# Two-layer joint-sequence transformer with four attention branches and gated merging

A Trainium2 kernel in Tile, and a series of changes to it. Each change is traced through the code, then its result is given.

Each layer normalises a 512-token and a 256-token stream, runs four attention branches (differential, MLA, GQA and sliding-window), merges them through tanh gates and ends in a feed-forward block. Matrix operands are split into a high and a low F32R part, and TensorE sums their products in one-bank PSUM tiles of the tags `d`, `s` and `pv`; `tr` takes transposes. The work is written as Python generators: `segment` interleaves `g_scores` of the next head with `g_plain` or `g_soft` of the present one and pulls projections and gates in between as fills. Branch outputs and gates go through DRAM tiles `od` and `gd` and are read back for the merge. Tile derives the waits that the data needs from the traced accesses, and each tag's `bufs` bounds how many of its tiles are alive.

## The inputs

The reference program's inputs, by name, type and shape:

~~~text
x: float32 [1, 512, 1024]
c: float32 [1, 1024]
ctx: float32 [1, 256, 1024]
c_ctx: float32 [1024]
w_mod: float32 [2, 1024, 6144]
b_mod: float32 [2, 6144]
w_in: float32 [2, 1024, 7712]
diff_lambda: float32 [2, 4, 64]
diff_subln: float32 [2, 128]
mla_q_norm: float32 [2, 256]
mla_kv_norm: float32 [2, 256]
mla_w_uq: float32 [2, 256, 768]
mla_w_ukv: float32 [2, 256, 1024]
gqa_q_norm: float32 [2, 64]
gqa_k_norm: float32 [2, 64]
swa_sink: float32 [2, 8]
w_branch: float32 [2, 4, 512, 1024]
w_out: float32 [2, 1024, 1024]
ffn_w_up: float32 [2, 1024, 5632]
ffn_conv_w: float32 [2, 3, 5632]
ffn_conv_b: float32 [2, 5632]
ffn_w_down: float32 [2, 2816, 1024]
final_norm: float32 [1024]
~~~

## The kernel

This version passes the check below. Parts that the changes do not touch are left out, as marked.

~~~python
import math
from contextlib import ExitStack
import numpy as np
import concourse.bass as bass
from concourse import mybir
from concourse.masks import make_identity
P = 128
NX, NC_, NT = 512, 256, 768
DM = 1024
KD = DM // P
FF = 2816
KF = FF // P
NUP = 2 * KF
EPS = 1e-6
NEG = -1e30
F32 = mybir.dt.float32
F32R = mybir.dt.float32r
AF = mybir.ActivationFunctionType
ALU = mybir.AluOpType
AX = mybir.AxisListType.X
PSUM = bass.MemoryType.PSUM
DRAM = bass.MemoryType.DRAM
SM_BMOD, SM_CONV, SM_SUBLN, SM_QN, SM_KVN, SM_GQ, SM_GK, SM_SINK, SM_N = (
    0, 48, 224, 225, 227, 229, 230, 231, 239)
PJ_BQ, PJ_CKV, PJ_KR, PJ_AQ, PJ_AK, PJ_CQ, PJ_CK, PJ_DQ, PJ_DK, PJ_G = (
    0, 2, 4, 5, 9, 13, 17, 18, 22, 23)
WN = 512
X_CHUNK = [(0, NX)]
ALL_CHUNKS = [(0, NX), (NX, NC_)]
class Ctx:
    pass
def _body(tc, io, dump):
# ... lines 33 to 35 left out
    def nm(s):
        cnt[0] += 1
        return f"{s}_{cnt[0]}"
    def pool(name, side, bufs=1):
        return es_.enter_context(tc.tile_pool(name=nm(name), bufs=bufs, side=side, reuse_waits="tile"))
    class Pool:
        def __init__(self, name, side, space=None):
# ... lines 43 to 48 left out
            self.p = self.ctx.enter_context(tc.tile_pool(**kw))
        def tile(self, shape, dt, tag, bufs=1):
            return self.p.tile(shape, dt, tag=tag, name=nm(tag), bufs=bufs)
        def close(self):
            self.ctx.close()
# ... lines 54 to 58 left out
    def ps_tile(tag, bufs=2):
        return psum.tile([P, 512], F32, tag, bufs)
    ident = glob.tile([P, P], F32, "ident")
    make_identity(nc, ident)
    mhalf = glob.tile([P, 16], F32, "mhalf")
    nc.vector.memset(mhalf, -0.5)
    def stt(out, in0, scalar, in1, op0, op1):
        nc.vector.scalar_tensor_tensor(out=out, in0=in0, scalar=scalar, in1=in1, op0=op0, op1=op1)
    def v_add(out, a, b):
        stt(out, a, 1.0, b, ALU.mult, ALU.add)
    def v_mul(out, a, b):
        stt(out, a, 1.0, b, ALU.mult, ALU.mult)
    def v_sub(out, a, b):
        stt(out, a, 1.0, b, ALU.mult, ALU.subtract)
    def v_max(out, a, b):
        stt(out, a, 1.0, b, ALU.mult, ALU.max)
    def split(hi, lo, src):
        nc.scalar.copy(hi, src)
        v_sub(lo, src, hi.bitcast(F32))
    def load_w(src):
        n = src.shape[-1]
        out = []
        for c0 in range(0, n, WN):
            w = min(WN, n - c0)
            raw = glob.tile([P, WN], F32, "wraw", 3)
            nc.sync.dma_start(raw[:, :w], src[:, c0:c0 + w])
            hi = glob.tile([P, WN], F32R, "whi", 4)
            lo = glob.tile([P, WN], F32R, "wlo", 4)
            split(hi[:, :w], lo[:, :w], raw[:, :w])
            for i in range(0, w, P):
                out.append((hi[:, i:i + P], lo[:, i:i + P]))
        return out
# ... lines 91 to 112 left out
    def bcast(m, n, pool=None, tag=None):
        nb = n // P
        if pool is not None:
            ex = pool.tile([P, NT], F32, tag, 1)
            nc.vector.tensor_copy(ex[:, :n].rearrange("p (a d) -> p a d", d=64),
                                  m.unsqueeze(2).to_broadcast([P, 2 * nb, 64]))
        outs = []
        for b0 in range(0, nb, 4):
            w = min(4, nb - b0)
            ps = ps_tile("tr")
            for j in range(w):
                c = b0 + j
                src = m[:, c:c + 1].to_broadcast([P, P]) if pool is None else ex[:, c * P:(c + 1) * P]
                nc.tensor.transpose(ps[:, j * P:(j + 1) * P], src, ident)
            outs.append((ps, b0 * P, w * P))
        return outs
    def tiny(n=12):
        return glob.tile([P, 12], F32, "tiny", 16)[:, :n]
    def rsqrt_mean(ss, n, dim):
        a = tiny(n)
        nc.vector.tensor_scalar(out=a, in0=ss, scalar1=1.0 / dim, scalar2=EPS, op0=ALU.mult, op1=ALU.add)
        r = tiny(n)
        nc.gpsimd.tensor_tensor(out=r, in0=a, in1=mhalf[:, :n], op=ALU.pow)
        return r
    csil = glob.tile([P, 16], F32, "csil")
    craw = glob.tile([P, 16], F32, "craw")
# ... lines 139 to 143 left out
    for l in range(2):
        s = glob.tile([P, SM_N], F32, f"small{l}")
        nc.sync.dma_start(s, io[f"small{l}"])
        smalls.append(s)
        modx.append(glob.tile([P, 48], F32, f"modx{l}"))
        modc.append(glob.tile([P, 48], F32, f"modc{l}"))
    def g_mod(l, j, with_ctx, pl):
        who = [(0, modx[l])] + ([(8, modc[l])] if with_ctx else [])
        pend = None
        for hf in range(2):
            c0 = j * DM + hf * 512
            accs = [pl.tile([P, 512], F32, "macc", 4) for _ in who]
            for k in range(KD):
                w = pl.tile([P, WN], F32, "wmraw", 4)
# ... lines 158 to 168 left out
            def pend(accs=accs, b=b):
                for (_, dst), acc in zip(who, accs):
                    colreduce(acc, 512, ALU.add, dst[:, b:b + 4])
                    stt(dst[:, b:b + 4], dst[:, b:b + 4], 1.0 if j in (1, 4) else 0.0,
                        smalls[l][:, SM_BMOD + b:SM_BMOD + b + 4], ALU.add, ALU.add)
# ... lines 174 to 176 left out
    def norm_mod(xt, chunks, l, jsh, jsc, hp, tmp):
        n = sum(c[1] for c in chunks)
        acc = tmp.tile([P, NT], F32, "nacc")
        for f in range(KD):
            if f == 0:
                nc.scalar.square(acc[:, :n], xt[f][:, :n])
            else:
                sq = tmp.tile([P, NT], F32, "nsq", 2)
# ... lines 185 to 191 left out
        for f in range(KD):
            t = tmp.tile([P, NT], F32, "nt", 2)
            h = hp.tile([P, NT], F32R, f"hh{f}")
            lo = hp.tile([P, NT], F32R, f"hl{f}")
            for (o, w), (ps, _, _) in zip(chunks, rb):
# ... lines 197 to 202 left out
                stt(lo[:, s], t[:, s], sh, h[:, s].bitcast(F32), ALU.add, ALU.subtract)
            hh.append(h)
            hl.append(lo)
        return hh, hl
    xd = None
    xcur = None
    xpool = None
    for l in range(2):
        last = l == 1
        qch = X_CHUNK if last else ALL_CHUNKS
        TQ = NX if last else NT
        NB = TQ // P
# ... lines 215 to 217 left out
        if l == 0:
            xpool = Pool("x", "right")
            xcur = []
            for f in range(KD):
                t = xpool.tile([P, NT], F32, f"x{f}")
                nc.sync.dma_start(t, io["xT"][f])
                xcur.append(t)
            mod0 = Pool("mod0", "right")
            for j in (1, 0):
                for _ in g_mod(0, j, True, mod0):
                    pass
            mod0.close()
            xd = [io["xT"][f] for f in range(KD)]
        else:
            xd = []
            for f in range(KD):
                d = dr.tile([P, NX], F32, f"xd{f}")
                nc.sync.dma_start(d, xcur[f][:, :NX])
                xd.append(d)
        tmp = Pool("ntmp", "right")
        hh, hl = norm_mod(xcur, ALL_CHUNKS, l, 0, 1, hp, tmp)
        tmp.close()
        xpool.close()
        dump(f"h{l}", hh[0].bitcast(F32))
        od = [[dr.tile([P, NT], F32, f"od{l}_{k}_{t}") for t in range(4)] for k in range(4)]
        gd = [dr.tile([P, NT], F32, f"gd{l}_{t}") for t in range(32)]
        ap = Pool("attn", "right")
        wp_ = io[f"wp{l}"]
        kvb = 3
        nt = 7 if not last else 6
        def cost(nk, chunks):
            return nk * 3 * sum(max(0.107, c[1] / 2400.0) for c in chunks)
        def g_dense(ws, rh, rl, chunks, evac):
            nk = len(ws)
            for (o, n) in chunks:
                ps = ps_tile("d")
                acc = 0.0
                for k, (wh, wl) in enumerate(ws):
                    mm(ps[:, :n], wh, rh[k][:, o:o + n], start=k == 0, stop=False)
                    mm(ps[:, :n], wh, rl[k][:, o:o + n], start=False, stop=False)
                    mm(ps[:, :n], wl, rh[k][:, o:o + n], start=False, stop=k == nk - 1)
                    acc += 3 * n / 2400.0
                    if acc > 0.9 and k < nk - 1:
                        yield acc
                        acc = 0.0
                evac(ps, o, n)
                yield acc
        def g_gate(t):
            ws = load_w(wp_[PJ_G + t])
            g = ap.tile([P, NT], F32, "gt", 1)
            yield from g_dense(ws, hh, hl, qch, lambda ps, o, n: nc.scalar.activation(
                g[:, o:o + n], ps[:, :n], AF.Tanh, scale=0.5))
            nc.sync.dma_start(gd[t][:, :TQ], g[:, :TQ])
        if not last:
            GQ = dict(m0=8, me=5, mo=10, da=16, db=16, dv=8, dc=16, ge=5, go=12, se=4, so=11)
        else:
            GQ = dict(m0=5, me=4, mo=8, da=10, db=10, dv=5, dc=10, ge=4, go=8, se=3, so=8)
        gates = [(g_gate(t), cost(KD, qch)) for t in range(32)]
        debt = [0.0]
        def gate_items(us):
            out = []
            debt[0] += us
            while gates and debt[0] > 0.5 * gates[0][1]:
                debt[0] -= gates[0][1]
                out.append(gates.pop(0))
            return out
        def stacks(src, o, n, dA, dB):
            s = slice(o, o + n)
            nc.scalar.copy(dA[0:64, s], src[0:64, :n])
            nc.scalar.copy(dB[64:128, s], src[64:128, :n])
            v_sub(dA[64:128, s], src[0:64, :n], dA[0:64, s].bitcast(F32))
            v_sub(dB[0:64, s], src[64:128, :n], dB[64:128, s].bitcast(F32))
        def swap_halves(k1):
            k2 = ap.tile([P, NT], F32R, "k2", kvb)
            nc.sync.dma_start(k2[0:64].bitcast(F32), k1[64:128].bitcast(F32))
            nc.sync.dma_start(k2[64:128].bitcast(F32), k1[0:64].bitcast(F32))
            return k2
        def tables(which):
            cs = []
            for e in range(2):
                t = ap.tile([P, NX], F32, f"tab{e}")
                nc.sync.dma_start(t, io["tabs"][which * 2 + e])
                cs.append(t)
            return cs
        def rope(raw, tab, dst):
            sw = ap.tile([P, NX], F32, "sw", 1)
            nc.sync.dma_start(sw[0:P:2], raw[1:P:2])
            nc.sync.dma_start(sw[1:P:2], raw[0:P:2])
            nc.gpsimd.tensor_tensor(out=raw, in0=raw, in1=tab[0], op=ALU.mult)
            nc.gpsimd.tensor_tensor(out=sw, in0=sw, in1=tab[1], op=ALU.mult)
            v_add(dst, raw, sw)
        def g_roped(ws, rh, rl, chunks, tab, done):
            raw = ap.tile([P, NX], F32, "raw", 1)
            t = ap.tile([P, NT], F32, "rt", 1)
            def evac(ps, o, n):
                nc.scalar.copy(raw if o == 0 else t[:, o:o + n], ps[:, :n])
                if o == 0:
                    rope(raw, tab, t[:, :NX])
            yield from g_dense(ws, rh, rl, chunks, evac)
            done(t)
        def normed_items(ws_fn, chunks, tab, gain, gp, done):
            n = sum(c[1] for c in chunks)
            st = {}
            def main():
                raw = ap.tile([P, NX], F32, "raw", 1)
                t = ap.tile([P, NT], F32, "rt", 1)
                sq = gp.tile([P, NT], F32, "nsq", 1)
                st["t"], st["sq"] = t, sq
                def evac(ps, o, w):
                    nc.scalar.square(sq[:, o:o + w], ps[:, :w])
                    nc.scalar.activation(raw if o == 0 else t[:, o:o + w], ps[:, :w], AF.Copy, scale=gain)
                    if o == 0:
                        rope(raw, tab, t[:, :NX])
                yield from g_dense(ws_fn(), hh, hl, chunks, evac)
            def post1():
                ss = tiny(2 * n // P)
                colreduce(st["sq"], n, ALU.add, ss, groups=2)
                st["r"] = rsqrt_mean(ss, 2 * n // P, 64)
                yield 0.7
            def post2():
                t = st["t"]
                for (ps, o, w) in bcast(st["r"], n, ap, "ex"):
                    v_mul(t[:, o:o + w], t[:, o:o + w], ps[:, :w])
                done(t)
                yield 0.7
            return (main(), cost(KD, chunks)), (post1(), 0.7), (post2(), 0.7)
        def q_pair(t, n, out):
            dA = ap.tile([P, NT], F32R, "qs", 4)
            dB = ap.tile([P, NT], F32R, "qs", 4)
            stacks(t[:, :n], 0, n, dA, dB)
            out[:] = [dA, dB]
        def k_pair(t, out):
            dA = ap.tile([P, NT], F32R, "k1", kvb)
            dB = ap.tile([P, NT], F32R, "k1", kvb)
            stacks(t, 0, NT, dA, dB)
            out[:] = [(dA, swap_halves(dA)), (dB, swap_halves(dB))]
        def load_wv(src):
            n = src.shape[-1]
            out = []
            for c0 in range(0, n, WN):
                raw = glob.tile([P, WN], F32, "wraw", 3)
                nc.sync.dma_start(raw, src[:, c0:c0 + WN])
                hi = glob.tile([P, WN], F32R, "whi", 4)
                lo = glob.tile([P, WN], F32R, "wlo", 4)
# ... lines 362 to 365 left out
        def g_v(src, rh, rl, nk, nh, out):
            V = ap.tile([P, 6, 512], F32R, "V", 1)
            out[:] = [V]
            wv = load_wv(src)
            for t in range(6):
# ... lines 371 to 383 left out
                yield min(nk, 4) * 3 * 0.107
        def v_item(src, rh, rl, nk, nh, out):
            return g_v(src, rh, rl, nk, nh, out), 6 * nk * 3 * 0.107
        def g_scores(u):
            qs, (k1, k2) = u["q"](), u["k"]()
            extra = u["extra"]() if "extra" in u else None
            swa = u.get("swa")
            spool, sbufs = u.get("spool", (ap, 10))
            chunks = []
            mx = ap.tile([P, NT], F32, "mx", 2)
            cc = None
            if not last:
                ps = ps_tile("s")
                for a in range(2):
                    ks = slice(NX + a * P, NX + (a + 1) * P)
                    oo = ps[:, a * NC_:(a + 1) * NC_]
                    mm(oo, k1[:, ks], qs[:, NX:NT], start=True, stop=False)
                    mm(oo, k2[:, ks], qs[:, NX:NT], start=False, stop=extra is None)
                    if extra is not None:
                        mm(oo, extra[1][:, ks], extra[0][:, NX:NT], start=False, stop=True)
                cc = spool.tile([P, NX], F32, "S", sbufs)
                nc.scalar.copy(cc, ps)
                v_max(mx[:, NX:NT], cc[:, :NC_], cc[:, NC_:])
                yield
            for i, kt in enumerate((4, 5, 0, 1, 2, 3)):
                q0, q1 = 0, NX
                if swa is not None and kt < 4:
                    q0, q1 = max(0, (kt - 1) * P), min(NX, (kt + 2) * P)
                n = q1 - q0
                ps = ps_tile("s")
                ks = slice(kt * P, (kt + 1) * P)
                mm(ps[:, :n], k1[:, ks], qs[:, q0:q1], start=True, stop=False)
                mm(ps[:, :n], k2[:, ks], qs[:, q0:q1], start=False, stop=extra is None)
                if extra is not None:
                    mm(ps[:, :n], extra[1][:, ks], extra[0][:, q0:q1], start=False, stop=True)
                S = spool.tile([P, NX], F32, "S", sbufs)
                if swa is not None and kt < 4:
                    b0 = P if kt == 0 else 0
                    v_add(S[:, :n], ps[:, :n], swa[:, b0:b0 + n])
                else:
                    nc.scalar.copy(S[:, :n], ps[:, :n])
                if i == 1:
                    v_max(mx[:, :NX], chunks[0][0], S)
                elif i > 1:
                    v_max(mx[:, q0:q1], mx[:, q0:q1], S[:, :n])
                chunks.append((S, kt, q0, n))
                yield
            u["chunks"], u["cc"] = chunks, cc
            m = tiny(NB)
            colreduce(mx, TQ, ALU.max, m)
            if "sink" in u:
                m2 = tiny(NB)
                nc.vector.tensor_scalar(out=m2, in0=m, scalar1=u["sink"][0], scalar2=None, op0=ALU.max)
                m = m2
            u["m"] = m
            yield 2
            mb = ap.tile([P, NT], F32, "mb", 2)
            for (ps, o, w) in bcast(m, TQ):
                nc.scalar.copy(mb[:, o:o + w], ps[:, :w])
            u["mb"] = mb
            yield
        def p_add(out, a, b):
            nc.gpsimd.tensor_tensor(out=out, in0=a, in1=b, op=ALU.add)
# ... lines 447 to 467 left out
        def sums(u, es, s_out):
            colreduce(es, TQ, ALU.add, s_out)
            if "sink" in u:
                e = tiny(NB)
                nc.scalar.activation(e, u["m"], AF.Exp, bias=u["sink"][1], scale=-u["scale"])
                v_add(s_out, s_out, e)
        def p_split(S, n):
            ph = ap.tile([P, NX], F32R, "ph", 2)
            pl = ap.tile([P, NX], F32R, "pl", 2)
            split(ph[:, :n], pl[:, :n], S[:, :n])
            return ph, pl
        def pv_cc(u, outs, lhs):
# ... lines 480 to 482 left out
            for a in range(2):
                ops = lhs(4 + a, ph, pl)
                for e, (w, p) in enumerate(ops):
                    mm(oc[:, :NC_], w, p[:, a * NC_:(a + 1) * NC_], start=a == 0 and e == 0,
                       stop=a == 1 and e == len(ops) - 1)
            outs[1] = oc
        def pv_chunk(u, outs, lhs, i):
            S, kt, q0, n = u["chunks"][i]
            if i == 0:
                outs[0] = ps_tile("pv")
            ph, pl = p_split(S, n)
            ops = lhs(kt, ph, pl)
            nl = len(u["chunks"])
            for e, (w, p) in enumerate(ops):
                mm(outs[0][:, q0:q0 + n], w, p[:, :n], start=i == 0 and e == 0,
                   stop=i == nl - 1 and e == len(ops) - 1)
        def spill_o(ot, k, t):
            nc.sync.dma_start(od[k][t][:, :TQ], ot[:, :TQ])
        def g_plain(u):
            pr = u["pair"]
            e, vh = u["e"], u["vh"]
            V = u["V"]()
            if e == 0:
                pr["ot"] = ap.tile([P, NT], F32, "ot", 2)
                pr["sp"] = tiny(2 * NB).rearrange("p (a b) -> p a b", b=2)
            ot, sp = pr["ot"], pr["sp"]
            es = ap.tile([P, NT], F32, "mx", 2)
            outs = {}
            def lhs(kt, ph, pl):
                w = V[:, kt, vh * P:(vh + 1) * P]
                return (w, ph), (w, pl)
            a, b = (0, 64) if e == 0 else (64, 0)
            def halves(ci):
                o, n = qch[ci]
                tm = ap.tile([P, NX], F32, "tm", 1)
                nc.scalar.copy(tm[a:a + 64, :n], outs[ci][b:b + 64, :n])
                v_add(ot[a:a + 64, o:o + n], outs[ci][a:a + 64, :n], tm[a:a + 64, :n])
            if u["cc"] is not None:
                exp_cc(u, es)
                pv_cc(u, outs, lhs)
                halves(1)
                yield
            for i in range(len(u["chunks"])):
                exp_chunk(u, es, i)
                pv_chunk(u, outs, lhs, i)
                yield
            halves(0)
            sums(u, es, sp[:, :, e])
            yield
            if e == 1:
                r = tiny(2 * NB)
                nc.vector.reciprocal(r, sp.rearrange("p a b -> p (a b)"))
                for (ps, o, w) in bcast(r, TQ, ap, "ex"):
                    v_mul(ot[:, o:o + w], ot[:, o:o + w], ps[:, :w])
                spill_o(ot, pr["k"], pr["t"])
                yield 0.5
        WA, WP, WS, WC = nt + 4, nt + 1.5, 0.3 * nt + 1.5, nt + 7
        def segment(streams, fill=(), front=()):
            q = [list(f) for f in fill]
            total = sum(f[1] for f in q)
            wt = sum(x[2] for x in streams)
            st = {"done": 0.0, "w": 0.0}
            live = [[g, lead] for g, lead, _ in streams]
            def pull(target):
                while q and st["done"] < target:
                    c = next(q[0][0], None)
                    if c is None:
                        q.pop(0)
                    else:
                        st["done"] += c
            def step(x, fills=True):
                w = next(x[0], "end")
                if w == "end":
                    live.remove(x)
                    return
                st["w"] += 1 if w is None else w
                if fills:
                    pull(total * st["w"] / wt)
            for f, _ in front:
                acc = 0.0
                for c in f:
                    acc += c
                    if acc > 2.0 and live and live[0][1] == 0:
                        acc = 0.0
                        step(live[0], False)
            i = 0
            while live:
                for x in list(live):
                    if i >= x[1]:
                        step(x)
                i += 1
            pull(1e9)
        mp = Pool("mla", "right")
        tab32 = tables(1)
        def run_all(*items):
            for g, _ in items:
                for _ in g:
                    pass
        def lora(idx, gain0):
# ... lines 582 to 584 left out
            hs = [mp.tile([P, NT], F32R, f"lh{idx}_{i}") for i in range(2)]
            ls = [mp.tile([P, NT], F32R, f"ll{idx}_{i}") for i in range(2)]
            st = {}
            def main():
                for i in range(2):
                    raw = ap.tile([P, NT], F32, "ot" if idx == PJ_BQ else "mx", 2)
                    raws.append(raw)
                    yield from g_dense(load_w(wp_[idx + i]), hh, hl, chunks,
                                       lambda ps, o, w: nc.scalar.copy(raw[:, o:o + w], ps[:, :w]))
                sq = ap.tile([P, NT], F32, "ex", 1)
                nc.scalar.square(sq[:, :n], raws[0][:, :n])
                sq2 = ap.tile([P, NT], F32, "mb", 2)
                nc.scalar.square(sq2[:, :n], raws[1][:, :n])
                v_add(sq[:, :n], sq[:, :n], sq2[:, :n])
                st["sq"] = sq
            def post():
                ss = tiny(n // P)
                colreduce(st["sq"], n, ALU.add, ss)
                r = rsqrt_mean(ss, n // P, 256)
                rb = bcast(r, n)
                for i in range(2):
                    for (ps, o, w) in rb:
# ... lines 607 to 611 left out
        kr = mp.tile([P, NT], F32R, "kr")
        def kr_done(t):
            krh = mp.tile([P, NT], F32R, "qrh")
            nc.scalar.copy(krh, t)
            nc.scalar.copy(kr[0:64], t[0:64])
            v_sub(kr[64:128], t[64:128], krh[64:128].bitcast(F32))
        (kvh, kvl), lm, lp = lora(PJ_CKV, SM_KVN)
        (qh, ql), lm2, lp2 = lora(PJ_BQ, SM_QN)
        Vm = [[], []]
        run_all(lm, lm2, lp, (g_roped(load_w(wp_[PJ_KR]), hh, hl, ALL_CHUNKS, tab32, kr_done), 0), lp2,
                v_item(io[f"wlv{l}"][0], kvh, kvl, 2, 4, Vm[0]))
        mla_scale = 96.0 ** -0.5
        qrs = {}
        def mla_rope_item(hg):
            def done(t):
                qrh = mp.tile([P, NT], F32R, "qrh")
                qrl = mp.tile([P, NT], F32R, "qrl")
                split(qrh[:, :TQ], qrl[:, :TQ], t[:, :TQ])
                qrs[hg] = (qrh, qrl)
            def g():
                yield from g_roped(load_w(io[f"wlr{l}"][hg]), qh, ql, qch, tab32, done)
            return g(), cost(2, qch)
        def mla_qr(h):
            src2 = qrs[h // 4]
            hq = (h % 4) * 32
            qr = mp.tile([P, NT], F32R, "qr", 2)
# ... lines 638 to 642 left out
        def mla_prep(pr):
            def g():
                wq = load_w(io[f"wln{l}"][pr])
                qs = [ap.tile([P, NT], F32R, "qs", 4) for _ in range(2)]
                yield from g_dense(wq[0:2], qh, ql, qch, lambda ps, o, n: stacks(ps, o, n, qs[0], qs[1]))
                ks = [ap.tile([P, NT], F32R, "k1", kvb) for _ in range(2)]
                yield from g_dense(wq[2:4], kvh, kvl, ALL_CHUNKS,
                                   lambda ps, o, n: stacks(ps, o, n, ks[0], ks[1]))
                for e in range(2):
                    mq[0][pr * 2 + e] = qs[e]
                    mq[1][pr * 2 + e] = (ks[e], swap_halves(ks[e]))
                    mq[2][pr * 2 + e] = mla_qr(pr * 2 + e)
            return g(), cost(2, qch) + cost(2, ALL_CHUNKS)
        def plain_units(k, qf, kf, vf, vhf, scale, **extra):
            us = []
            pr = None
            for h in range(8):
                if h % 2 == 0:
                    pr = dict(k=k, t=h // 2)
                u = dict(q=qf(h), k=kf(h), V=vf(h), vh=vhf(h), scale=scale, e=h % 2, pair=pr)
                for key, fn in extra.items():
                    u[key] = fn(h)
                us.append(u)
            return us
        mu = plain_units(1, lambda h: (lambda: mq[0][h]), lambda h: (lambda: mq[1][h]),
                         lambda h: (lambda: Vm[h // 4][0]), lambda h: h % 4, mla_scale,
                         extra=lambda h: (lambda: (mq[2][h], kr)))
        run_all(mla_rope_item(0), mla_prep(0))
        segment([(g_scores(mu[0]), 0, WA)], gate_items(GQ["m0"]))
        for h in range(8):
            A = [(g_scores(mu[h + 1]), 0, WA)] if h < 7 else []
            front = [v_item(io[f"wlv{l}"][1], kvh, kvl, 2, 4, Vm[1])] if h == 4 else []
            fill = []
            if h % 2 == 0 and h < 6:
                if h == 2:
                    fill.append(mla_rope_item(1))
                fill.append(mla_prep(h // 2 + 1))
                fill += gate_items(GQ["me"])
            elif h < 7:
                fill += gate_items(GQ["mo"])
            dq = [[], []]
            if h == 7:
                tab64 = tables(0)
                fill.append((g_roped(load_w(wp_[PJ_AK]), hh, hl, ALL_CHUNKS, tab64, lambda t: k_pair(t, dq[1])),
                             cost(KD, ALL_CHUNKS)))
                fill.append((g_roped(load_w(wp_[PJ_AQ]), hh, hl, qch, tab64, lambda t: q_pair(t, TQ, dq[0])),
                             cost(KD, qch)))
            segment(A + [(g_plain(mu[h]), 1 if A else 0, WP)], fill, front)
        mp.close()
        dp = Pool("diff", "right")
        lam = dp.tile([P, 8], F32, "lam")
        lt = dp.tile([P, 128], F32, "lamt")
        lraw = dp.tile([P, 256], F32, "lamr")
        nc.sync.dma_start(lraw, io[f"lam{l}"])
        lv = lraw.rearrange("p (a b d) -> p a b d", a=2, b=2)
        lt3 = lt.rearrange("p (a d) -> p a d", a=2)
        v_mul(lt3, lv[:, :, 0, :], lv[:, :, 1, :])
        nc.vector.tensor_reduce(out=lam[:, 0:2], in_=lt3, op=ALU.add, axis=AX)
        nc.scalar.activation(lam[:, 2:4], lam[:, 0:2], AF.Exp)
        stt(lam[:, 4:5], lam[:, 2:3], float(lam_init), lam[:, 3:4], ALU.add, ALU.subtract)
        nc.vector.tensor_scalar(out=lam[:, 5:6], in0=sm[:, SM_SUBLN:SM_SUBLN + 1], scalar1=1.0 - lam_init,
                                scalar2=0.0, op0=ALU.mult, op1=ALU.add)
        dqs = {0: dq}
        Vd = [[], []]
        def diff_prep(h):
            d = dqs.setdefault(h, [[], []])
            def gk():
                yield from g_roped(load_w(wp_[PJ_AK + h]), hh, hl, ALL_CHUNKS, tab64, lambda t: k_pair(t, d[1]))
            def gq():
                yield from g_roped(load_w(wp_[PJ_AQ + h]), hh, hl, qch, tab64, lambda t: q_pair(t, TQ, d[0]))
            return [(gk(), cost(KD, ALL_CHUNKS)), (gq(), cost(KD, qch))]
        def g_soft(u):
            es = ap.tile([P, NT], F32, "mx", 2)
# ... lines 716 to 718 left out
            for i in range(len(u["chunks"])):
                exp_chunk(u, es, i)
                yield 0.3
            u["s"] = tiny(NB)
            sums(u, es, u["s"])
            yield 1.5
        def g_comb(h, u0, u1):
            s0, s1 = u0["s"], u1["s"]
            r1, cf = tiny(NB), tiny(NB)
            nc.vector.reciprocal(r1, s1)
            stt(cf, s0, lam[:, 4:5], r1, ALU.mult, ALU.mult)
            cb = ap.tile([P, NT], F32, "mb", 2)
            for (ps, o, w) in bcast(cf, TQ):
                nc.scalar.copy(cb[:, o:o + w], ps[:, :w])
            yield 3
            V = Vd[h // 2][0]
            hb = (h % 2) * 256
            def lhs(kt, ph, pl):
                vh, vl = V[:, kt, hb:hb + P], V[:, kt, hb + P:hb + 2 * P]
                return (vh, ph), (vh, pl), (vl, ph)
            outs = {}
            ot = ap.tile([P, NT], F32, "ot", 2)
            sq = dp.tile([P, NT], F32, "sq", 1)
            def evac(ci):
                o, n = qch[ci]
                nc.scalar.copy(ot[:, o:o + n], outs[ci][:, :n])
                nc.scalar.square(sq[:, o:o + n], outs[ci][:, :n])
            if not last:
# ... lines 747 to 759 left out
            yield 1
            ss, r0 = tiny(NB), tiny(NB)
            colreduce(sq, TQ, ALU.add, ss)
            nc.vector.reciprocal(r0, s0)
            v_mul(ss, ss, r0)
            v_mul(ss, ss, r0)
            r = rsqrt_mean(ss, NB, 128)
            v_mul(r, r, r0)
            yield 3
            for (ps, o, w) in bcast(r, TQ):
                stt(ot[:, o:o + w], ot[:, o:o + w], lam[:, 5:6], ps[:, :w], ALU.mult, ALU.mult)
            spill_o(ot, 0, h)
            yield 0
        du = []
        for h in range(4):
            for m in (1, 0):
                u = dict(q=(lambda h=h, m=m: dqs[h][0][m]), k=(lambda h=h, m=m: dqs[h][1][m]), scale=0.125)
                if m == 1:
                    u["spool"] = (dp, 16)
                du.append(u)
        gqq = {}
        gkv, skv = [], []
        Vg = []
        gp = None
        gq_, gk_ = sm[:, SM_GQ:SM_GQ + 1], sm[:, SM_GK:SM_GK + 1]
        def gqa_q(t4):
            d = gqq.setdefault(t4, [])
            return normed_items(lambda: load_w(wp_[PJ_CQ + t4]), qch, tab64, gq_, dp,
                                lambda t: q_pair(t, TQ, d))
        segment([(g_scores(du[0]), 0, WA)], [v_item(io[f"wv{l}"][0], hh, hl, KD, 2, Vd[0])])
        gu = plain_units(2, lambda h: (lambda: gqq[h // 2][h % 2]), lambda h: (lambda: gkv[h // 4]),
                         lambda h: (lambda: Vg[0]), lambda h: h // 4, 0.125)
        gu[0]["spool"] = (dp, 16)
        for h in range(4):
            u1, u0 = du[2 * h], du[2 * h + 1]
            st = [(g_scores(u0), 1 if h else 0, WA), (g_soft(u1), 1, WS)]
            if h:
                st.insert(0, (g_comb(h - 1, du[2 * h - 1], du[2 * h - 2]), 0, WC))
            if h < 3:
                fill = diff_prep(h + 1)
            else:
                km, k1_, k2_ = normed_items(lambda: load_w(wp_[PJ_CK]), ALL_CHUNKS, tab64, gk_, dp,
                                            lambda t: k_pair(t, gkv))
                qm, q1_, q2_ = gqa_q(0)
                g2 = gate_items(GQ["da"])
                fill = [km] + g2[:1] + [k1_, qm, k2_] + g2[1:] + [q1_, q2_]
            segment(st, fill)
            nxt = g_scores(du[2 * h + 2]) if h < 3 else g_scores(gu[0])
            if h == 2:
                fill = [v_item(io[f"wv{l}"][1], hh, hl, KD, 2, Vd[1])] + gate_items(GQ["dv"])
            else:
                fill = gate_items(GQ["db"])
            segment([(nxt, 0, WA), (g_soft(u0), 1, WS)], fill)
        segment([(g_comb(3, du[7], du[6]), 0, WC)], gate_items(GQ["dc"]))
        band = ap.tile([P, 384], F32, "band")
        nc.sync.dma_start(band, io["band"])
        sink8 = ap.tile([P, 8], F32, "sink8")
        nc.vector.tensor_scalar(out=sink8, in0=sm[:, SM_SINK:SM_SINK + 8], scalar1=8.0, scalar2=0.0,
                                op0=ALU.mult, op1=ALU.add)
        sqq = {}
        def swa_q(t4):
            d = sqq.setdefault(t4, [])
            def g():
                yield from g_roped(load_w(wp_[PJ_DQ + t4]), hh, hl, qch, tab64, lambda t: q_pair(t, TQ, d))
            return g(), cost(KD, qch)
        def swa_k():
            def g():
                yield from g_roped(load_w(wp_[PJ_DK]), hh, hl, ALL_CHUNKS, tab64, lambda t: k_pair(t, skv))
            return g(), cost(KD, ALL_CHUNKS)
        su = plain_units(3, lambda h: (lambda: sqq[h // 2][h % 2]), lambda h: (lambda: skv[h // 4]),
                         lambda h: (lambda: Vg[0]), lambda h: 2 + h // 4, 0.125,
                         swa=lambda h: band,
                         sink=lambda h: (sink8[:, h:h + 1], sm[:, SM_SINK + h:SM_SINK + h + 1]))
        allu = gu + su
        oh = [[None] * 4 for _ in range(4)]
        ol = [[None] * 4 for _ in range(4)]
        def load_o(k, pl):
            for t in range(4):
                o = pl.tile([P, TQ], F32, "oraw", 2)
                nc.sync.dma_start(o, od[k][t][:, :TQ])
                dump(f"o{l}_{k}_{t}", o)
                oh[k][t] = pl.tile([P, TQ], F32R, f"oh{k}_{t}")
                ol[k][t] = pl.tile([P, TQ], F32R, f"ol{k}_{t}")
                split(oh[k][t], ol[k][t], o)
        maccs = [None] * KD
        wbs = {}
        def g_merge(f, k, gpool):
            if k % 2 == 0 or (f, k // 2) not in wbs:
                wbs[(f, k // 2)] = load_w(io[f"wb{l}"][f, k // 2])
            ws = wbs[(f, k // 2)][(k % 2) * 4:(k % 2) * 4 + 4]
            g = gpool.tile([P, TQ], F32, "g", 3)
            nc.sync.dma_start(g, gd[k * 8 + f][:, :TQ])
            first = maccs[f] is None
            if first:
                maccs[f] = mc.tile([P, TQ], F32, f"macc{f}")
            macc = maccs[f]
            def evac(ps, o, n):
                if first:
                    stt(macc[:, o:o + n], g[:, o:o + n], 1.0, ps[:, :n], ALU.add, ALU.mult)
                else:
                    stt(g[:, o:o + n], g[:, o:o + n], 1.0, ps[:, :n], ALU.add, ALU.mult)
                    nc.gpsimd.tensor_tensor(out=macc[:, o:o + n], in0=macc[:, o:o + n],
                                            in1=g[:, o:o + n], op=ALU.add)
            yield from g_dense(ws, oh[k], ol[k], qch, evac)
        for i in range(16):
            A = [(g_scores(allu[i + 1]), 0, WA)] if i < 15 else []
            fill = []
            front = []
            if i == 0:
                front = [v_item(io[f"wv{l}"][2], hh, hl, KD, 4, Vg)]
            if i == 6:
                dp.close()
            if i == 13:
                run_all(*gates)
                hp.close()
                mc = Pool("macc", "left")
                oa = Pool("oa", "left")
                load_o(1, oa)
                load_o(0, oa)
                p1 = [(g_merge(f, k, oa), cost(4, qch)) for f in range(KD) for k in (0, 1)]
            if i % 2 == 0:
                if i < 6:
                    qm, q1_, q2_ = gqa_q(i // 2 + 1)
                    g2 = gate_items(GQ["ge"])
                    fill += [qm] + g2[:1] + [q1_] + g2[1:] + [q2_]
                elif i < 14:
                    if i == 6:
                        fill.append(swa_k())
                    fill.append(swa_q((i - 6) // 2))
                    fill += gate_items(GQ["se"])
            elif i < 13:
                fill += gate_items(GQ["go"] if i < 8 else GQ["so"])
            if i >= 14:
                fill += p1[:2]
                del p1[:2]
            segment(A + [(g_plain(allu[i]), 1 if A else 0, WP)], fill, front)
        ap.close()
        ob = Pool("ob", "right")
        mods = iter(())
        if not last:
            mods = (x for j in (2, 3, 4) for x in g_mod(0, j, True, ob))
        def run_dense(gens, tick):
            for g in gens:
                for _ in g:
                    tick()
        cnt_ = [0]
        def tick():
            cnt_[0] += 1
            if cnt_[0] % 4 == 0:
                next(mods, None)
# ... lines 910 to 915 left out
        for f in range(KD):
            run_dense([g_merge(f, k, ob) for k in (2, 3)], tick)
            macc = maccs[f]
            h = mpool.tile([P, TQ], F32R, f"mh{f}")
            lo = mpool.tile([P, TQ], F32R, f"ml{f}")
            nc.scalar.mul(h, macc, 0.5)
            stt(lo, macc, 0.5, h.bitcast(F32), ALU.mult, ALU.subtract)
            mh.append(h)
            ml.append(lo)
        for _ in mods:
            pass
# ... lines 927 to 930 left out
        for f in range(KD):
            pss = dense(load_w(io[f"wo{l}"][f]), mh, ml, qch, ("d", "s", "pv"))
            xo = xt.tile([P, TQ], F32, "xo", 3)
            nc.sync.dma_start(xo, xd[f][:, :TQ])
            xn = xpool.tile([P, TQ], F32, f"xn{f}")
            for (o, n), ps in zip(qch, pss):
                md = modx[l] if o == 0 else modc[l]
                stt(xn[:, o:o + n], ps[:, :n], md[:, 16 + f:17 + f], xo[:, o:o + n], ALU.mult, ALU.add)
            xnew.append(xn)
        xt.close()
        mpool.close()
# ... lines 942 to 945 left out
        tmp = Pool("ntmp", "right")
        hh, hl = norm_mod(xcur, qch, l, 3, 4, h2, tmp)
        tmp.close()
        fp = Pool("ffn", "right")
# ... lines 950 to 954 left out
        def ftags():
            cyc[0] += 1
            return (("d", "s"), ("pv", "d"), ("s", "pv"))[cyc[0] % 3]
        gates_up = {}
        def up(f):
            uv = []
            for part in range(2):
# ... lines 962 to 964 left out
                u = fp.tile([P, TQ], F32, f"u{part}", 2)
# ... lines 966 to 972 left out
            th = fp.tile([P, TQ], F32, "th", 2)
# ... lines 974 to 976 left out
            a = fp.tile([P, TQ], F32R, "ah", 9)
            b = fp.tile([P, TQ], F32R, "al", 9)
# ... lines 979 to 1004 left out
    acc = fin.tile([P, NX], F32, "facc")
    for f in range(KD):
        if f == 0:
            nc.scalar.square(acc, xcur[f])
        else:
            sq = fin.tile([P, NX], F32, "fsq", 2)
# ... lines 1011 to 1016 left out
    gfin = fin.tile([P, KD], F32, "gfin")
    nc.sync.dma_start(gfin, io["gfin"])
    for f in range(KD):
        o = fin.tile([P, NX], F32, "fo", 3)
# ... lines 1021 to 1044 left out
def _band():
    a = np.arange(P)[:, None]
    b = np.arange(P)[None, :]
    m = np.zeros((P, 384), np.float32)
    m[:, 0:128] = np.where(a <= b, 0.0, NEG)
    m[:, 256:384] = np.where(a >= b, 0.0, NEG)
    return m
def _ktile(w):
    k, n = w.shape
    return w.reshape(k // P, P, n // P, P).transpose(2, 1, 0, 3).reshape(n // P, P, k)
def _layout(i):
    A = {}
# ... lines 1057 to 1062 left out
    for l in range(2):
        W = i["w_in"][l]
        offs = np.cumsum([0, 512, 512, 512, 256, 288, 512, 128, 128, 512, 128, 128, 4096])
        aq, ak, av, bq, bkv, cq, ck, cv, dq, dk, dv, g = [W[:, offs[j]:offs[j + 1]] for j in range(12)]
        kr = bkv[:, 256:]
        A[f"wp{l}"] = _ktile(np.concatenate(
            [bq, bkv[:, :256], kr, kr, kr, kr, aq, ak, cq, ck, dq, dk, g], axis=1))
        vs = [av[:, :256], av[:, 256:], np.concatenate([cv, dv], axis=1)]
        A[f"wv{l}"] = np.stack([v.reshape(KD, P, 256).transpose(1, 0, 2).reshape(P, KD * 256) for v in vs])
        uq = i["mla_w_uq"][l].reshape(256, 8, 96)
        ukv = i["mla_w_ukv"][l].reshape(256, 8, 128)
# ... lines 1074 to 1093 left out
        s[:, SM_GQ] = np.tile(i["gqa_q_norm"][l], 2)
        s[:, SM_GK] = np.tile(i["gqa_k_norm"][l], 2)
        s[:, SM_SINK:SM_SINK + 8] = i["swa_sink"][l][None]
        A[f"lam{l}"] = np.tile(i["diff_lambda"][l].reshape(1, 256), (P, 1))
        A[f"small{l}"] = s
    return {k: np.ascontiguousarray(v) for k, v in A.items()}
def kernel(**inputs):
    import concourse.bacc as bacc
    import concourse.tile as tile
    from concourse.bass_utils import run_bass_kernel_spmd as run
    arrays = _layout({k: np.asarray(v) for k, v in inputs.items()})
    nc = bacc.Bacc("TRN2", target_bir_lowering=False, num_devices=1,
                   dynamic_dma_scratch_size=1024)
    io = {k: nc.dram_tensor(k + "_d", a.shape, mybir.dt.from_np(a.dtype), kind="ExternalInput").ap()
          for k, a in arrays.items()}
    io["out"] = nc.dram_tensor("out_d", (KD, P, NX), F32, kind="ExternalOutput").ap()
    with tile.TileContext(nc, schedule_with_timeline_sim=True) as tc:
        _body(tc, io, lambda name, t: None)
    r = run(nc, [{k + "_d": a for k, a in arrays.items()}], core_ids=[0])
    o = np.asarray(r.results[0]["out_d"])
    return np.ascontiguousarray(o.reshape(DM, NX).T).reshape(1, NX, DM)
~~~

## The check

Each version is built for the chip and then run in the instruction-level simulator with its race detector on. The run must end, and the outputs must be finite and agree with the reference within bounds. A version can fail by a data race (a PSUM bank conflict among them), a semaphore race, a deadlock, NaN or inf, wrong values, a read of memory that it has not written, or a refusal by the build. The simulator fills memory that was never written with NaN and refuses most reads of bytes that still belong to an earlier tile. Tile gives a tile its slot at its first write; tiles of one tag take their slots in the order in which the code first writes them, while other ready work may be reordered; a deadlock over slots is found when the kernel is built.

## Change 1, to the kernel above

~~~diff
--- before.py
+++ after.py
@@ -1107,7 +1107,7 @@
     io = {k: nc.dram_tensor(k + "_d", a.shape, mybir.dt.from_np(a.dtype), kind="ExternalInput").ap()
           for k, a in arrays.items()}
     io["out"] = nc.dram_tensor("out_d", (KD, P, NX), F32, kind="ExternalOutput").ap()
-    with tile.TileContext(nc, schedule_with_timeline_sim=True) as tc:
+    with tile.TileContext(nc) as tc:
         _body(tc, io, lambda name, t: None)
     r = run(nc, [{k + "_d": a for k, a in arrays.items()}], core_ids=[0])
     o = np.asarray(r.results[0]["out_d"])
~~~

The change drops `schedule_with_timeline_sim=True`, so the `TileContext` schedules the same traced code with its default setting. Two things are to be checked: whether the slots of tags such as `tiny`, `S`, `whi` and `wlo` can always be released for the tiles that wait for them under that schedule, and whether every ordering, including the `od` and `gd` round trips, rests on dependencies Tile tracks.

In layer 0 a unit writes seven `S` tiles. With `g_plain` at lead 1, `g_scores` of the next unit has written i+1 tiles at iteration i and `g_plain` has stepped through i-1, but chunk 0's tile is read again with chunk 1, so up to 10 of 10 are alive; the one front step at `h == 4` makes 11, and one write waits there for `g_plain`'s chunk 1, which needs no new `S`. At i = 0 of the sixteen-unit loop the front takes more steps, but there the present unit's tiles lie in `dp`. A `load_w` of 1024 columns takes two `whi` and two `wlo`. `pull` works on one fill at a time, and the eager loads (`PJ_KR`, or `PJ_AK` with `PJ_AQ`) reach four. Front steps pass `False`, so the four tiles of `load_wv` meet no `load_w`. A pair's `sp` is read one unit later, well inside sixteen `tiny`. So likely each write that finds its slot still held in code order waits only for work that can go ahead of it, whichever ready work is preferred.

`od` and `gd` come from `dr.tile`. `spill_o` and `g_gate` write them, `load_o` and `g_merge` read them, and `run_all(*gates)` is traced before `p1`. The Trainium skill ("DMA: Bandwidth & Descriptors") orders such DMAs only by a completion semaphore; Tile places that wait from the traced accesses, which the flag leaves alone.

Verdict: it passes the check.

Result: the version passed the check.

## Change 2, to the kernel above

~~~diff
--- before.py
+++ after.py
@@ -244,6 +244,7 @@
         ap = Pool("attn", "right")
         wp_ = io[f"wp{l}"]
         kvb = 3
+        BL = 3
         nt = 7 if not last else 6
         def cost(nk, chunks):
             return nk * 3 * sum(max(0.107, c[1] / 2400.0) for c in chunks)
@@ -269,9 +270,9 @@
                 g[:, o:o + n], ps[:, :n], AF.Tanh, scale=0.5))
             nc.sync.dma_start(gd[t][:, :TQ], g[:, :TQ])
         if not last:
-            GQ = dict(m0=8, me=5, mo=10, da=16, db=16, dv=8, dc=16, ge=5, go=12, se=4, so=11)
+            GQ = dict(m0=8, me=5, mo=10, da=16, db=16, dv=8, dc=16, ge=8, go=6, gc=3, se=10, so=4)
         else:
-            GQ = dict(m0=5, me=4, mo=8, da=10, db=10, dv=5, dc=10, ge=4, go=8, se=3, so=8)
+            GQ = dict(m0=5, me=4, mo=8, da=10, db=10, dv=5, dc=10, ge=6, go=4, gc=2, se=8, so=2)
         gates = [(g_gate(t), cost(KD, qch)) for t in range(32)]
         debt = [0.0]
         def gate_items(us):
@@ -527,16 +528,25 @@
                 pv_chunk(u, outs, lhs, i)
                 yield
             halves(0)
+            yield 0.7
             sums(u, es, sp[:, :, e])
-            yield
             if e == 1:
-                r = tiny(2 * NB)
-                nc.vector.reciprocal(r, sp.rearrange("p a b -> p (a b)"))
-                for (ps, o, w) in bcast(r, TQ, ap, "ex"):
-                    v_mul(ot[:, o:o + w], ot[:, o:o + w], ps[:, :w])
-                spill_o(ot, pr["k"], pr["t"])
-                yield 0.5
-        WA, WP, WS, WC = nt + 4, nt + 1.5, 0.3 * nt + 1.5, nt + 7
+                pend_fin.append(pr)
+            yield 0.5
+        def g_finish(pr):
+            ot, sp = pr["ot"], pr["sp"]
+            r = tiny(2 * NB)
+            nc.vector.reciprocal(r, sp.rearrange("p a b -> p (a b)"))
+            for (ps, o, w) in bcast(r, TQ, ap, "ex"):
+                v_mul(ot[:, o:o + w], ot[:, o:o + w], ps[:, :w])
+            spill_o(ot, pr["k"], pr["t"])
+            yield 0.5
+        pend_fin = []
+        def fin_streams():
+            out = [(g_finish(p), 2, 0.5) for p in pend_fin]
+            del pend_fin[:]
+            return out
+        WA, WP, WS, WC = nt + 4, nt + 1.2, 0.3 * nt + 1.5, nt + 7
         def segment(streams, fill=(), front=()):
             q = [list(f) for f in fill]
             total = sum(f[1] for f in q)
@@ -687,7 +697,7 @@
                              cost(KD, ALL_CHUNKS)))
                 fill.append((g_roped(load_w(wp_[PJ_AQ]), hh, hl, qch, tab64, lambda t: q_pair(t, TQ, dq[0])),
                              cost(KD, qch)))
-            segment(A + [(g_plain(mu[h]), 1 if A else 0, WP)], fill, front)
+            segment(fin_streams() + A + [(g_plain(mu[h]), BL if A else 0, WP)], fill, front)
         mp.close()
         dp = Pool("diff", "right")
         lam = dp.tile([P, 8], F32, "lam")
@@ -786,7 +796,7 @@
             d = gqq.setdefault(t4, [])
             return normed_items(lambda: load_w(wp_[PJ_CQ + t4]), qch, tab64, gq_, dp,
                                 lambda t: q_pair(t, TQ, d))
-        segment([(g_scores(du[0]), 0, WA)], [v_item(io[f"wv{l}"][0], hh, hl, KD, 2, Vd[0])])
+        segment(fin_streams() + [(g_scores(du[0]), 0, WA)], [v_item(io[f"wv{l}"][0], hh, hl, KD, 2, Vd[0])])
         gu = plain_units(2, lambda h: (lambda: gqq[h // 2][h % 2]), lambda h: (lambda: gkv[h // 4]),
                          lambda h: (lambda: Vg[0]), lambda h: h // 4, 0.125)
         gu[0]["spool"] = (dp, 16)
@@ -861,11 +871,15 @@
                     nc.gpsimd.tensor_tensor(out=macc[:, o:o + n], in0=macc[:, o:o + n],
                                             in1=g[:, o:o + n], op=ALU.add)
             yield from g_dense(ws, oh[k], ol[k], qch, evac)
+        carry = []
         for i in range(16):
             A = [(g_scores(allu[i + 1]), 0, WA)] if i < 15 else []
             fill = []
             front = []
             if i == 0:
+                qm, q1_, q2_ = gqa_q(1)
+                fill += [qm, q1_]
+                carry = [q2_]
                 front = [v_item(io[f"wv{l}"][2], hh, hl, KD, 4, Vg)]
             if i == 6:
                 dp.close()
@@ -878,21 +892,26 @@
                 load_o(0, oa)
                 p1 = [(g_merge(f, k, oa), cost(4, qch)) for f in range(KD) for k in (0, 1)]
             if i % 2 == 0:
-                if i < 6:
-                    qm, q1_, q2_ = gqa_q(i // 2 + 1)
-                    g2 = gate_items(GQ["ge"])
-                    fill += [qm] + g2[:1] + [q1_] + g2[1:] + [q2_]
-                elif i < 14:
-                    if i == 6:
+                fill += carry
+                carry = []
+                fill += gate_items(GQ["ge"] if i < 6 else GQ["se"] if i < 13 else 0)
+            elif i < 13:
+                t4 = (i + 3) // 2
+                if t4 < 4:
+                    qm, q1_, q2_ = gqa_q(t4)
+                    g2 = gate_items(GQ["go"])
+                    fill += g2[:1] + [qm] + g2[1:]
+                    carry = [q1_] + gate_items(GQ["gc"]) + [q2_]
+                else:
+                    fill += gate_items(GQ["so"])
+                    if t4 == 4:
                         fill.append(swa_k())
-                    fill.append(swa_q((i - 6) // 2))
-                    fill += gate_items(GQ["se"])
-            elif i < 13:
-                fill += gate_items(GQ["go"] if i < 8 else GQ["so"])
+                    fill.append(swa_q(t4 - 4))
             if i >= 14:
                 fill += p1[:2]
                 del p1[:2]
-            segment(A + [(g_plain(allu[i]), 1 if A else 0, WP)], fill, front)
+            segment(fin_streams() + A + [(g_plain(allu[i]), BL if A else 0, WP)], fill, front)
+        segment(fin_streams())
         ap.close()
         ob = Pool("ob", "right")
         mods = iter(())
~~~

The change moves pair normalisation and spill into a deferred `g_finish` stream, starts `g_plain` after `BL` steps, and re-spaces the query and gate fills using `carry`. Two things are to be checked: whether the ten `S` slots and two `ot` slots can still be released with the longer lead and later finish, and whether each `gqq`, `sqq` and `skv` entry is produced before `g_scores` reads it.

In layer 0 the seven `S` tiles of unit u are alive when `g_scores` of u+1 starts. Iterations 0 to 3 write four more before `g_plain`'s first step, so the eleventh write waits. The work that frees a slot, `exp_cc` and `pv_cc` of unit u, takes `es` from `mx` (two slots, the other is the new unit's), `ph`, `pl` and `pv`. None of these tags has a tile queued behind `S`, so that work goes ahead; afterwards each iteration writes one and `g_plain` steps through one, but chunk 0's tile is released only with chunk 1's, so for a while two copies wait. Layer 1 reaches 6 + 5 = 11, since chunk 0's tile is still read with chunk 1, and one copy waits. `g_finish` has lead 2 and the next unit lead 3, so a pair's `ot` is spilled before the next pair's is first written, and the last one before `ap.close()`.

`segment` ends with `pull(1e9)`, so a segment's fills precede the next segment. `gqq[1]` is made at i = 0 and read at 1. `carry` completes `gqq[2]` and `gqq[3]` at 2 and 4, read at 3 and 5. `skv` and `sqq[0]` are made at 5, read at 7; there `k1` holds `gkv[1]` plus two, which is `kvb`. `sqq[1]` to `sqq[3]` are made at 7, 9, 11 and read at 9, 11, 13.

Verdict: it passes the check.

Result: the version passed the check.

## Change 3, on top of change 2

~~~diff
--- before.py
+++ after.py
@@ -572,9 +572,10 @@
                 acc = 0.0
                 for c in f:
                     acc += c
-                    if acc > 2.0 and live and live[0][1] == 0:
+                    lead0 = [x for x in live if x[1] == 0]
+                    if acc > 2.0 and lead0:
                         acc = 0.0
-                        step(live[0], False)
+                        step(lead0[0], False)
             i = 0
             while live:
                 for x in list(live):
~~~

The change makes the front loop in `segment` step the first live stream whose lead is 0, instead of only `live[0]`. Two things are to be checked: whether the `S` slots suffice when `g_scores` advances during the front at `h == 4` and then keeps its `BL` lead, and whether the deferred `g_finish` still releases `ot` and `sp` before later tiles need their slots.

At `h == 4` the live list is `g_finish` (lead 2), `g_scores` of unit 5 (lead 0) and `g_plain` of unit 4 (lead 3), so `lead0[0]` is `g_scores`. The front item is priced 6 * 2 * 3 * 0.107 = 3.85 in yields of 0.642, so `acc > 2.0` is met once and one step is taken. With iterations 0 to 3 that makes five `S` writes before `g_plain` starts: 7 + 5 = 12 against ten slots. The two excess copies wait in the two `s` banks. `exp_cc` and `pv_cc` in `g_plain`'s first step need `mx`, `ph`, `pl` and `pv`, and no tile of these stands behind a waiting `S`. The step consumes `cc`, and the later steps consume the chunks, chunk 0's tile being released once `exp_chunk` of chunk 1 has read it, so the copies follow. In layer 1 the count before `g_plain` starts is 6 + 5 = 11, and one copy waits there.

The front step touches neither `ot` nor `sp`. Pair 1's `g_finish` runs at iteration 2 and reads `sp`, normalises and spills; pair 2 first writes `ot` at iteration 3 or later, and pair 0 was finished at `h == 2`. At i = 0 of the sixteen-unit loop `pend_fin` is empty, so `lead0[0]` is `live[0]`.

Verdict: it passes the check.

Result: the version passed the check.

## Change 4, on top of change 3

~~~diff
--- before.py
+++ after.py
@@ -698,7 +698,7 @@
                              cost(KD, ALL_CHUNKS)))
                 fill.append((g_roped(load_w(wp_[PJ_AQ]), hh, hl, qch, tab64, lambda t: q_pair(t, TQ, dq[0])),
                              cost(KD, qch)))
-            segment(fin_streams() + A + [(g_plain(mu[h]), BL if A else 0, WP)], fill, front)
+            segment(A + [(g_plain(mu[h]), 1 if A else 0, WP)], fill, front)
         mp.close()
         dp = Pool("diff", "right")
         lam = dp.tile([P, 8], F32, "lam")
~~~

The change removes `fin_streams()` from the MLA loop's segments and returns the `g_plain` lead there from `BL` to 1. Two things are to be checked: whether the two `ot` slots can serve all four MLA pairs while `pend_fin` waits for the `du[0]` segment, and whether the `sp` tiles held until then leave the `tiny` ring enough slots to progress.

`pr["ot"]` is taken at every even `h` from two slots, and a pair's tile is last read in `g_finish`. No MLA segment calls `fin_streams()` now, so pairs 0 and 1 keep both slots until the segment of `du[0]`. In layer 0 at `h == 4`, pair 2 first writes `ot` in the `v_add` of `halves(1)`. That write waits and holds the only `tm` and the accumulator `oc`. `halves(0)` then waits for `tm`, so `outs[0]` stays as well: both `pv` slots are held and unit 5's products wait.

The `sp` tiles are four of sixteen `tiny`, so their number is harmless, but the order of that tag closes the circle. Unit 5 can split `cc` and one chunk into the two `ph` slots; its other five `S` tiles stay. Even if all ready work moves ahead, only five of unit 6's seven `S` tiles fit in ten slots, so its `m`, a `tiny`, is never written. Pair 0's `g_finish` first writes `r`, a later `tiny`, which must follow that `m`. So `ot` waits for `r`, `r` for `m`, `m` for unit 5's products, those for `tm`, and `tm` for `ot`.

Verdict: it deadlocks.

Result: the version deadlocked.

~~~text
DeadlockException: Deadlock detected!
Tile ot_577_2392 (needed by I-2409, InstTensorScalarPtr from kernel.py::66) is waiting for a slot of tag 'ot' of pool 'attn_161' (bufs=2); all of that tag's slots are held by ot_316_1243, ot_437_1772.
Tile tm_628_2612 (needed by I-2613, InstTensorCopy from kernel.py::519) is waiting for a slot of tag 'tm' of pool 'attn_161' (bufs=1); all of that tag's slots are held by tm_583_2407.
Tile pv_645_2674 (needed by I-2679, InstMatmult from kernel.py::487) is waiting for a slot of tag 'pv' of pool 'psum_2' (bufs=2); all of that tag's slots are held by pv_580_2398, pv_589_2432.
Tile ph_656_2718 (needed by I-2720, InstTensorCopy from kernel.py::76) is waiting for a slot of tag 'ph' of pool 'attn_161' (bufs=2); all of that tag's slots are held by ph_646_2675, ph_652_2702.
[cut]
~~~
